# A change to a kernel

A Trainium2 kernel in Tile for eight cores. Each change is traced through the code before it is run; then its result is given, and at the end why.

## The inputs

From the reference program:

~~~python
D_MODEL = 1024
BATCH = 1
SEQ = 512
DEPTH = 2
DA_HEADS = 4
DA_QK_DIM = 64
DA_V_DIM = 2 * DA_QK_DIM
DA_WIDTH = DA_HEADS * DA_V_DIM
Q_BLOCK = 128
HG_HEADS = 4
HG_K = 128
HG_V = 128
HG_KW = HG_HEADS * HG_K
HG_WIDTH = HG_HEADS * HG_V
HG_CHUNK = 64
SG_GROUPS = 8
SG_CHUNK = 128
SG_WIDTH = D_MODEL
SG_GROUP_DIM = SG_WIDTH // SG_GROUPS
REL_BUCKETS = 32
REL_MAX_DIST = 128
D_FF = -(-8 * D_MODEL // (3 * 256)) * 256
N_EVEN = (DEPTH + 1) // 2
N_ODD = DEPTH // 2
EVEN_SPLITS = (DA_WIDTH, DA_WIDTH, DA_WIDTH, HG_KW, HG_KW, HG_KW, HG_WIDTH, HG_WIDTH)
EVEN_IN = sum(EVEN_SPLITS)
ODD_IN = 2 * SG_WIDTH
EPS = 1e-6
kernel_name = 'hybrid_diffattn_hgrn2_sgu_encoder'
_drawn_inputs = setup_float32
def setup_float32(seed: int = 0) -> dict:
    key = jax.random.key(0)
    ks = jax.random.split(key, 22)
    def nrm(k, shape, scale):
        return jax.random.normal(k, shape, jnp.float32) * scale
    return {
        'x': nrm(ks[0], (BATCH, SEQ, D_MODEL), 1.0),
        'rel_bias': nrm(ks[1], (REL_BUCKETS, DA_HEADS), 0.5),
        'norm_mix': 1.0 + nrm(ks[2], (DEPTH, D_MODEL), 0.02),
        'norm_ffn': 1.0 + nrm(ks[3], (DEPTH, D_MODEL), 0.02),
        'norm_final': 1.0 + nrm(ks[4], (D_MODEL,), 0.02),
        'w_in_even': nrm(ks[5], (N_EVEN, D_MODEL, EVEN_IN), D_MODEL ** -0.5),
        'w_out_even': nrm(ks[6], (N_EVEN, DA_WIDTH + HG_WIDTH, D_MODEL), (DA_WIDTH + HG_WIDTH) ** -0.5),
        'lambda_q1': nrm(ks[7], (N_EVEN, DA_QK_DIM), 0.1),
        'lambda_k1': nrm(ks[8], (N_EVEN, DA_QK_DIM), 0.1),
        'lambda_q2': nrm(ks[9], (N_EVEN, DA_QK_DIM), 0.1),
        'lambda_k2': nrm(ks[10], (N_EVEN, DA_QK_DIM), 0.1),
        'da_subln': 1.0 + nrm(ks[11], (N_EVEN, DA_V_DIM), 0.02),
        'hg_lb_fwd': nrm(ks[12], (N_EVEN, HG_KW), 0.1),
        'hg_lb_bwd': nrm(ks[13], (N_EVEN, HG_KW), 0.1),
        'hg_norm': 1.0 + nrm(ks[14], (N_EVEN, HG_V), 0.02),
        'w_in_odd': nrm(ks[15], (N_ODD, D_MODEL, ODD_IN), D_MODEL ** -0.5),
        'sg_norm': 1.0 + nrm(ks[16], (N_ODD, SG_WIDTH), 0.02),
        'sg_w': nrm(ks[17], (N_ODD, SG_GROUPS, SG_CHUNK, SG_CHUNK), SG_CHUNK ** -0.5),
        'sg_b': 1.0 + nrm(ks[18], (N_ODD, SG_GROUPS, SG_CHUNK), 0.1),
        'w_out_odd': nrm(ks[19], (N_ODD, SG_WIDTH, D_MODEL), SG_WIDTH ** -0.5),
        'w_ffn_in': nrm(ks[20], (DEPTH, D_MODEL, 2 * D_FF), D_MODEL ** -0.5),
        'w_ffn_out': nrm(ks[21], (DEPTH, D_FF, D_MODEL), D_FF ** -0.5),
    }
def setup_float32(seed=0):
    import zlib
    import numpy as np
    out = dict(_drawn_inputs(seed))
    spreads = {}
    factors = {'norm_ffn': 3.325,
     'norm_final': 23.544,
     'lambda_q2': 6.661,
     'lambda_k2': 8.0,
     'da_subln': 4.415,
     'hg_norm': 6.483,
     'sg_norm': 106.75,
     'lambda_q1': 64.0,
     'lambda_k1': 64.0,
     'sg_b': 21.487}
    for name, (base, spread) in spreads.items():
        noise = np.random.default_rng([zlib.crc32(name.encode()), seed]).standard_normal(out[name].shape)
        drawn = base * np.exp(spread * noise) if base else spread * noise
        out[name] = __import__('jax').numpy.asarray(drawn.astype(out[name].dtype))
    for name, factor in factors.items():
        out[name] = (out[name] * factor).astype(out[name].dtype)
    return out
def setup_inputs():
    return {k: jnp.asarray(v).astype(jnp.bfloat16) for k, v in setup_float32(0).items()}
~~~

## The kernel

This version passes the check below. Parts that the changes do not touch are left out, as marked.

~~~python
import contextlib
import numpy as np
import ml_dtypes
import concourse.bass as bass
from concourse import mybir
ALL = ("core_a", "core_b", "hbm")
BF = mybir.dt.bfloat16
F32 = mybir.dt.float32
ACT = mybir.ActivationFunctionType
OP = mybir.AluOpType
AX = mybir.AxisListType
G = [list(range(8))]
EPS = 1e-6
LEVELS = [64, 32, 16, 8, 4, 2, 1]
NL = 9 * 128
def input_shard_spec():
    return {
        "rel_bias": (None, ("core_a", "core_b")),
        "sg_w": (None, ALL, None, None),
        "sg_b": (None, ALL, None),
        "sg_norm": (None, ALL),
    }
def _bucket(rel):
    n = abs(rel)
    base = 16 if rel > 0 else 0
    if n < 8:
        return base + n
    for i, t in enumerate((12, 16, 23, 32, 46, 64, 91)):
        if n < t:
            return base + 8 + i
    return base + 15
def _scan_matrices():
    M = np.zeros((128, NL), np.float32)
    for li, B in enumerate(LEVELS):
        for t in range(128):
            mid = (t // (2 * B)) * 2 * B + B
            if t >= mid:
                M[mid:t + 1, li * 128 + t] = 1
            else:
                M[t + 1:mid, li * 128 + t] = 1
    for t in range(128):
# ... lines 42 to 44 left out
def _block_masks():
    m = np.zeros((128, 5, 32), np.float32)
    for li, B in enumerate((8, 4, 2, 1)):
        for j in range(128):
            for i in range(32):
                jj = j % 32
                if jj // (2 * B) == i // (2 * B) and (jj // B) % 2 == 0 and (i // B) % 2 == 1:
                    m[j, li, i] = 1
    for j in range(128):
        m[j, 4, j % 32] = 1
    return m
CW = NL + 160 + 768
SW = 128 + 128 + 64
def _constants():
    M = _scan_matrices()
# ... lines 60 to 62 left out
    K = _block_masks()
    Kr = K[::-1, :, ::-1]
    cb = np.zeros((8, 128, CW), np.float32)
    for c in range(8):
        cb[c, :, 0:NL] = M if c % 2 == 0 else Mr
        cb[c, :, NL:NL + 160] = (K if c % 2 == 0 else Kr).reshape(128, 160)
        for li, B in enumerate((64, 32, 16)):
            first = ((np.arange(128) // B) % 2 == 0).astype(np.float32)
            kf = first if c % 2 == 0 else 1 - first
            o = NL + 160 + li * 128
            cb[c, :, o:o + 128] = kf
# ... lines 74 to 90 left out
    for c in range(2):
        for d in range(5):
            for m in range(255):
                blk = 128 * (d - 1) * (1 if c % 2 == 0 else -1)
                oh[_bucket(blk + m - 127), c * 1280 + d * 256 + m] = 1
    bf = ml_dtypes.bfloat16
    return cb.astype(bf), cs.astype(bf), cf, oh.astype(bf)
def kernel(tc, ins, outs):
    nc = tc.nc
    PE, DVE, AC, POOL, SP = nc.tensor, nc.vector, nc.scalar, nc.gpsimd, nc.sync
    out = outs[0][0]
    cb_d, cs_d, cf_d, oh_d = (nc.inline_tensor(a, name=n) for a, n in zip(_constants(), ("k_cb", "k_cs", "k_cf", "k_oh")))
    pid = SP.partition_id()
    par = pid % 2
    head = pid // 2
    x = ins["x"][0]
    with contextlib.ExitStack() as st:
        sb = st.enter_context(tc.sbuf_pool(name="sb", bufs=1))
        wk = st.enter_context(tc.sbuf_pool(name="wk", bufs=2))
        bg = st.enter_context(tc.sbuf_pool(name="bg", bufs=8))
        pools = [tc.psum_pool(name="ps", bufs=5), tc.psum_pool(name="pp", bufs=3)]
        pools = [(p, p.__enter__()) for p in pools]
        ps, psd = pools[0][1], pools[1][1]
        def bank(name, dt=F32):
            return ps.tile([128, 512 if dt == F32 else 1024], dt, name=name, tag="ps")
        def bank2(name, dt=F32):
            return psd.tile([128, 512 if dt == F32 else 1024], dt, name=name, tag="pd")
        tc.keep_in_program_order(AC.preload_act_table_set("natural_log_exp_and_others"))
        cs = sb.tile([128, SW], BF, name="cs")
        AC.dma_start(out=cs[:], in_=cs_d[:, :])
        nrow0 = sb.tile([8, 128], BF, name="nrow0")
        POOL.dma_start(out=nrow0[:], in_=ins["norm_mix"][0].rearrange("(k p) -> k p", p=128))
        nrow = sb.tile([35, 128], BF, name="nrow")
        POOL.dma_start(out=nrow[0:16, :], in_=ins["norm_mix"][:, :].rearrange("l (k p) -> (l k) p", p=128))
        oh = sb.tile([32, 1280], BF, name="oh")
        rb = sb.tile([32, 1], BF, name="rb")
        POOL.dma_start(out=rb[:], in_=ins["rel_bias"][:, :])
        POOL.dma_start(out=nrow[16:32, :], in_=ins["norm_ffn"][:, :].rearrange("l (k p) -> (l k) p", p=128))
        POOL.dma_start(out=nrow[32:33, :], in_=ins["hg_norm"][:, :])
        POOL.dma_start(out=nrow[33:34, :], in_=ins["da_subln"][:, :])
        POOL.dma_start(out=nrow[34:35, :], in_=ins["sg_norm"][:, :])
        lamt = sb.tile([128, 4, 64], BF, name="lamt")
        for i, n in enumerate(("lambda_q1", "lambda_k1", "lambda_q2", "lambda_k2")):
            POOL.dma_start(out=lamt[:, i, :], in_=ins[n][0].partition_broadcast(128))
        xt = []
        xr = x.rearrange("(b p) d -> b p d", p=128)
        for a in range(4):
            t = [par * 3, par + 1, 2 - par, 3 - par * 3][a]
            xa = bg.tile([128, 1024], BF, name=f"x{a}", tag="ev")
            SP.dma_start(out=xa[:], in_=xr[bass.ds(t, 1)].squeeze(0))
            xt.append(xa[:])
        W = ins["w_in_even"][0].rearrange("(k p) n -> p k n", p=128)
        win = sb.tile([128, 8, 896], BF, name="win", tag="win")
        wtok, wch = win[:, :, 0:384], win[:, :, 384:896]
        def load_w(dst, off):
            SP.dma_start(out=dst, in_=W[:, :, bass.ds(off, 128)])
        cb = sb.tile([128, CW], BF, name="cb")
        cf = sb.tile([128, 258], F32, name="cf")
        load_w(wtok[:, :, 0:128], 2048 + par * 512 + head * 128)
        load_w(wch[:, :, 0:128], 1536 + head * 128)
        SP.dma_start(out=cb[:], in_=cb_d[bass.ds(pid, 1)].squeeze(0))
        load_w(wtok[:, :, 128:256], 3072 + head * 128)
        SP.dma_start(out=oh[:], in_=oh_d[:, bass.ds(par * 1280, 1280)])
        SP.dma_start(out=cf[:], in_=cf_d[bass.ds(pid, 1)].squeeze(0))
        load_w(wch[:, :, 128:256], 512 + head * 128)
        load_w(wch[:, :, 256:384], 0 + head * 128)
        load_w(wtok[:, :, 256:384], 1024 + head * 128)
        load_w(wch[:, :, 384:512], 3584 + head * 128)
        wfi = [None, None]
        def load_wfi(l, gate=None, part=(0, 2)):
            if wfi[l] is None:
                wfi[l] = sb.tile([128, 8, 704], BF, name=f"wfi{l}", tag=("wfi", "win")[l])
            w = wfi[l]
            Wf = ins["w_ffn_in"][l].rearrange("(k p) n -> p k n", p=128)
            for h in range(*part):
                if gate is not None:
                    tc.keep_in_program_order(POOL.tensor_copy(w[0:1, 0, 352 * h:352 * h + 1], gate))
                SP.dma_start(out=w[:, :, 352 * h:352 * h + 352], in_=Wf[:, :, bass.ds(pid * 352 + 2816 * h, 352)])
        wfo = [[None] * 3, [None] * 3]
        def load_wfo(l, c, gate=None, part=(0, 4)):
            m = 96 if c == 2 else 128
            if wfo[l][c] is None:
                wfo[l][c] = sb.tile([128, 8, 1024], BF, name=f"wfo{l}{c}", tag=f"wfo{c}")
            w = wfo[l][c]
            Wo = ins["w_ffn_out"][l].rearrange("(r f) n -> f r n", r=8)
            for q in range(*part):
                if gate is not None:
                    tc.keep_in_program_order(POOL.tensor_copy(w[0:1, 2 * q, 0:1], gate))
                SP.dma_start(out=w[0:m, 2 * q:2 * q + 2], in_=Wo[c * 128:c * 128 + m, 2 * q:2 * q + 2])
        MT = cb[:, 0:NL]
        masks = cb[:, NL:NL + 160].rearrange("p (l i) -> p l i", i=32)
        I, J = cs[:, 0:128], cs[:, 128:256]
# ... lines 183 to 187 left out
        nhalf = sb.tile([128, 64], F32, name="nhalf")
        DVE.memset(nhalf[:], -0.5)
        neg1 = sb.tile([128, 1], F32, name="neg1")
        DVE.memset(neg1[:], -1.0)
        ones128 = sb.tile([128, 128], BF, name="ones128")
        DVE.memset(ones128[:], 1.0)
        onesb = ones128[:, 0:1]
        one1 = sb.tile([1, 128], BF, name="one1")
        DVE.memset(one1[:], 1.0)
        def warm(n, r=1):
            w = bank("warm")
            rhs = ones128[:].unsqueeze(1).broadcast_to([128, r, 128])
            for i in range(n):
                tc.keep_in_program_order(PE.matmul(w[:, 0:128 * r].rearrange("p (r t) -> p r t", r=r), lhsT=ones128[:], rhs=rhs, start=True, stop=True))
        def rstd_of(ms, name, eps=True):
            w = ms.shape[-1]
            r = sb.tile([ms.shape[0], w], F32, name=name)
            if eps:
                POOL.tensor_scalar(r[:], ms, EPS, None, OP.add)
                ms = r[:]
            POOL.tensor_tensor(r[:], ms, nhalf[0:ms.shape[0], 0:w], OP.pow)
            return r
        epst = sb.tile([128, 1], F32, name="epst")
        DVE.memset(epst[:], EPS)
        def rstd_act(ms, out_, tmp):
            AC.activation(tmp, ms, ACT.Ln, bias=epst[0:ms.shape[0]])
            AC.activation(out_, tmp, ACT.Exp, scale=-0.5)
        def sig(dst, src, n, name, tag=None):
            e = wk.tile([128, n], BF, name=name + "e", tag="sge")
            AC.activation(e[:], src, ACT.Exp, scale=-1.0)
            DVE.tensor_scalar(e[:], e[:], 2.0 ** 63, None, OP.min)
            l = wk.tile([128, n], F32, name=name + "l", tag="sgl")
            AC.activation(l[:], e[:], ACT.Ln, bias=1.0)
            AC.activation(dst, l[:], ACT.Exp, scale=-1.0)
        warm(50)
        gT0 = sb.tile([128, 8], F32, name="gT0")
# ... lines 224 to 226 left out
        hnT = sb.tile([128, 8, 512], BF, name="hnT", tag="hn")
        ssx = sb.tile([128, 4], F32, name="ssx")
        for a in range(4):
            junk = wk.tile([128, 1024], BF, name="junk", tag="junk")
            if a % 2 == 0:
                AC.activation(junk[:], xt[a], ACT.Square, scale=1.0 / 32, accum_out=ssx[:, a:a + 1])
            else:
                DVE.scalar_tensor_tensor(junk[:], xt[a], 1.0 / 1024, xt[a], OP.mult, OP.mult, accum_out=ssx[:, a:a + 1])
            r = sb.tile([128, 2], F32, name=f"rx{a}")
            rstd_act(ssx[:, a:a + 1], r[:, 0:1], r[:, 1:2])
            dr = wk.tile([128, 128], BF, name="dr", tag="vn")
            AC.activation(dr[:], I, ACT.Copy, scale=r[:, 0:1])
            T = slice(a * 128, (a + 1) * 128)
            for h in range(2):
# ... lines 241 to 243 left out
                if h == 0:
                    DVE.tensor_tensor(hnT[:, 0:4, T], tp[:].rearrange("p (k t) -> p k t", k=4), gT0[:, 0:4].unsqueeze(2).broadcast_to([128, 4, 128]), OP.mult)
                else:
                    DVE.tensor_tensor(hnT[:, 4:6, T], tp[:, 0:256].rearrange("p (k t) -> p k t", k=2), gT0[:, 4:6].unsqueeze(2).broadcast_to([128, 2, 128]), OP.mult)
                    for k in range(2, 4):
                        AC.activation(hnT[:, 4 + k, T], tp[:, k * 128:(k + 1) * 128], ACT.Copy, scale=gT0[:, 4 + k:5 + k])
        kk = sb.tile([128, 4, 128], BF, name="kk")
        itok = sb.tile([128, 4, 128], BF, name="itok", tag="s6")
        vtok = sb.tile([128, 4, 128], BF, name="vtok", tag="s7")
        payA = sb.tile([128, 8, 4, 16], BF, name="payA")
        payB = sb.tile([128, 8, 4, 16], BF, name="payB")
# ... lines 255 to 259 left out
        def chan(lo, n, name):
            p = bank(name)
            for k in range(8):
                PE.matmul(p[:, 0:n], lhsT=wch[:, k, lo:lo + 128], rhs=hnT[:, k, 0:n], start=k == 0, stop=k == 7)
            return p
        def tok(lo, tiles, name):
            p = bank(name)
            for a in range(tiles):
                for k in range(8):
                    PE.matmul(p[:, a * 128:(a + 1) * 128], lhsT=hnT[:, k, a * 128:(a + 1) * 128], rhs=wtok[:, k, lo:lo + 128], start=k == 0, stop=k == 7)
            return p
        pq = chan(0, 512, "pq")
        ez = sb.tile([128, 512], BF, name="ez")
        lT = sb.tile([128, 4, 128], BF, name="lT", tag="s5")
        for u in range(2):
            U = slice(256 * u, 256 * u + 256)
# ... lines 276 to 278 left out
        gT = sb.tile([128, 35], F32, name="gT")
# ... lines 280 to 284 left out
        subc = sb.tile([128, 1], F32, name="subc")
        DVE.tensor_scalar(subc[:], gT[:, 33:34], 0.8, None, OP.mult)
        bd = nc.dram_tensor("bd_scr", [1408], BF)
        brow = sb.tile([1, 1408], BF, name="brow", tag="wfo2")
        POOL.memset(brow[:, 1280:1408], 0.0)
        for lo, hi in ((0, 512), (512, 1024), (1024, 1280)):
            pb = bank("pb")
            PE.matmul(pb[0:1, 0:hi - lo], lhsT=rb[:], rhs=oh[:, lo:hi], start=True, stop=True)
            DVE.tensor_copy(brow[:, lo:hi], pb[0:1, 0:hi - lo])
        SP.dma_start(out=bd[:], in_=brow[0])
        hank = sb.tile([128, 5, 128], BF, name="hank")
        bap = bd[:]
        hank_src = bass.AP(bap.tensor, bap.offset, [[1, 128], [256, 5], [1, 128]])
        SP.dma_start(out=hank[:], in_=hank_src)
        xown = sb.tile([128, 512], BF, name="xown")
        xo = x.rearrange("(b r p) (h f) -> r h b p f", b=4, p=16, h=2)
        for h in range(2):
            SP.dma_start(out=xown[64 * h:64 * h + 64, :], in_=xo[bass.ds(pid, 1)].squeeze(0)[h])
        woe = sb.tile([128, 8, 1024], BF, name="woe", tag="wo")
        for q in range(2):
            SP.dma_start(out=woe[:, 4 * q:4 * q + 4], in_=ins["w_out_even"][0].rearrange("(k p) n -> p k n", p=128)[:, 4 * q:4 * q + 4])
        load_wfi(0)
        wuv = sb.tile([128, 8, 256], BF, name="wuv")
        Wd = ins["w_in_odd"][0].rearrange("(k p) n -> p k n", p=128)
        load_wfo(0, 0)
        r4 = lambda t: t[:].rearrange("p (a i) -> p a i", a=4)
        qT = sb.tile([128, 512], BF, name="qT", tag="s0")
        dk = sb.tile([128, 512], BF, name="dk", tag="s1")
        dq = sb.tile([128, 256], BF, name="dq")
        E = sb.tile([128, 9, 4, 128], BF, name="E", tag="wfo1")
        def decays(c):
            for a in range(4):
                pd = bank2("pd")
                PE.matmul(pd[:, 0:384], lhsT=lT[:, a, :], rhs=MT[:, c * 384:(c + 1) * 384], start=True, stop=True)
                AC.activation(E[:, 3 * c:3 * c + 3, a, :], pd[:, 0:384].rearrange("p (l i) -> p l i", l=3), ACT.Exp, scale=-1.0)
        lz = wk.tile([128, 512], F32, name="lz", tag="sgl")
        AC.activation(lz[:], ez[:], ACT.Ln, bias=1.0)
        fz = wk.tile([128, 512], BF, name="fz", tag="sge")
# ... lines 323 to 325 left out
        kT = sb.tile([128, 512], BF, name="kT", tag="s2")
# ... lines 327 to 331 left out
        sq = wk.tile([128, 512], BF, name="sq", tag="act")
# ... lines 333 to 342 left out
        km = sb.tile([128, 3, 512], BF, name="km")
        qm = sb.tile([128, 3, 512], BF, name="qm")
        for m_, t_, h_ in ((km, kT, half_k), (qm, qT, half_q)):
            for l in (2, 0, 1):
                (POOL if l == 2 else DVE).tensor_tensor(m_[:, l].rearrange("p (a i) -> p a i", a=4), r4(t_), h_[:, l, :].unsqueeze(1).broadcast_to([128, 4, 128]), OP.mult)
        Kx = sb.tile([128, 8, 512], BF, name="Kx", tag="wfo2")
        Qx = sb.tile([128, 8, 512], BF, name="Qx")
# ... lines 350 to 355 left out
        DVE.tensor_tensor(Kx[:, 6], Ef[:, 6], kT[:], OP.mult)
        POOL.tensor_tensor(Kx[:, 7], Ef[:, 8], kT[:], OP.mult)
        DVE.tensor_tensor(Qx[:, 6], Ef[:, 6], qT[:], OP.mult)
        POOL.tensor_tensor(Qx[:, 7], Ef[:, 7], qT[:], OP.mult)
        xk = lambda l, a: Kx[:, l, a * 128:(a + 1) * 128]
        xq = lambda l, a: Qx[:, l, a * 128:(a + 1) * 128]
        T32 = sb.tile([128, 4], F32, name="T32")
        DVE.tensor_scalar(T32[:], E[:, 7, :, 127], m0, None, OP.mult)
        DVE.scalar_tensor_tensor(T32[:], E[:, 7, :, 0], m1, T32[:], OP.mult, OP.add)
        QX = sb.tile([128, 3, 128], BF, name="QX")
# ... lines 366 to 368 left out
        attT = sb.tile([128, 4, 128], BF, name="attT")
# ... lines 370 to 379 left out
        for qa in range(2):
            es, rs = [], []
            ess.append((es, rs))
            for s in range(2):
                pss = bank("pss")
                P = slice(64 * s, 64 * s + 64)
                PE.matmul(pss[:], lhsT=dq[P, qa * 128:(qa + 1) * 128], rhs=dk[P, :], start=True, stop=False)
                PE.matmul(pss[:], lhsT=J, rhs=hank[:, 1 - qa:5 - qa, :], start=False, stop=True)
                nm = sb.tile([128, 1], F32, name=f"nm{qa}{s}")
                DVE.tensor_reduce(nm[:], pss[:], AX.X, OP.max, negate=True)
                e = wk.tile([128, 512], BF, name=f"e{s}", tag=("hi", "lo")[s])
                sm = sb.tile([128, 1], F32, name=f"sm{qa}{s}")
                AC.activation(e[:], pss[:], ACT.Exp, bias=nm[:], accum_out=sm[:])
                r = sb.tile([128, 1], F32, name=f"r{qa}{s}")
# ... lines 394 to 396 left out
        attc = sb.tile([128, 6, 128], BF, name="attc")
        PAIRS = [(0, 1), (0, 2), (0, 3), (1, 2), (1, 3), (2, 3)]
        rhsq = {(0, 1): xq(7, 1), (0, 2): QX[:, 0, :], (0, 3): QX[:, 1, :], (1, 2): xq(7, 2), (1, 3): QX[:, 2, :], (2, 3): xq(7, 3)}
        msk = sb.tile([128, 5, 4, 32], BF, name="msk")
        for l0, l1 in ((4, 5), (0, 4)):
# ... lines 402 to 404 left out
            for lv in range(l0, l1):
                for a in range(4):
                    for q in range(4):
                        s1 = slice(a * 128 + 32 * q, a * 128 + 32 * q + 32)
                        s2 = slice(32 * q, 32 * q + 32)
                        L, R = (kT[:, s1], qT[:, s1]) if lv == 4 else (Kx[:, 3 + lv, s1], Qx[:, 3 + lv, s1])
# ... lines 411 to 421 left out
        sg = wk.tile([128, 256], BF, name="sg", tag="xc")
# ... lines 423 to 425 left out
        le = sb.tile([128, 2, 64], F32, name="le")
        POOL.tensor_tensor(le[:, 0], lamt[:, 0], lamt[:, 1], OP.mult)
        POOL.tensor_tensor(le[:, 1], lamt[:, 2], lamt[:, 3], OP.mult)
        ls = sb.tile([128, 2], F32, name="ls")
        DVE.tensor_reduce(ls[:], le[:], AX.X, OP.add)
        lx = sb.tile([128, 2], F32, name="lx")
        AC.activation(lx[:], ls[:], ACT.Exp)
        nlam = sb.tile([128, 1], F32, name="nlam")
        DVE.scalar_tensor_tensor(nlam[:], lx[:, 1:2], -0.2, lx[:, 0:1], OP.add, OP.subtract)
        pTs = []
        for qa in range(2):
            es, rs = ess[qa]
            c2 = sb.tile([128, 1], F32, name=f"c2{qa}")
            DVE.tensor_tensor(c2[:], rs[1][:], nlam[:], OP.mult)
            dg = wk.tile([128, 2, 128], BF, name="dg", tag="vn")
# ... lines 441 to 446 left out
            pT = wk.tile([128, 4, 128], BF, name="pT", tag="pT")
            pTs.append(pT)
            for h in range(2):
                H = slice(2 * h, 2 * h + 2)
                src = tp[:].rearrange("p (k q) -> p k q", k=4)[:, H]
                if h == 0:
                    DVE.tensor_copy(pT[:, H], src)
                else:
                    AC.activation(pT[:, H], src, ACT.Copy)
        pa4 = pat[:].rearrange("p (a i) -> p a i", a=4)
# ... lines 457 to 479 left out
        gA = sb.tile([128, 8, 4, 16], BF, name="gA")
        gB = sb.tile([128, 8, 4, 16], BF, name="gB")
        fl = lambda t: t[:].rearrange("p R b t -> p R (b t)")
        with tc.collective(replica_groups=G, shared_outs=[gA[:], gB[:]], sems=2) as cc:
            ra, rb_ = cc.sems
            i1 = cc.remote_dma_broadcast_einops(fl(gB), fl(payB), remote_sem=rb_, rearrange="R p S f -> S p R f")
            i2 = cc.remote_dma_broadcast_einops(fl(gA), fl(payA), remote_sem=ra, rearrange="R p S f -> S p R f")
            cc.wait_inc(rb_, i1, acquire=[gB[:]])
            cc.wait_inc(ra, i2, acquire=[gA[:]])
        oT = sb.tile([128, 8, 64], BF, name="oT")
        b4 = lambda ap: ap.rearrange("p h (b t) -> p h b t", b=4)
        def rev(ap):
            d = [list(e) for e in ap.ap]
            st_, n = d[2]
            d[2] = [-st_, n]
            return bass.AP(ap.tensor, ap.offset + st_ * (n - 1), d)
        ob = sb.tile([128, 4, 64], BF, name="ob")
        og = sb.tile([128, 4, 64], BF, name="og")
        oa = sb.tile([128, 4, 64], BF, name="oa")
        sqo = wk.tile([128, 512], BF, name="sqo", tag="act")
# ... lines 500 to 512 left out
        rso = wk.tile([128, 512], F32, name="rso", tag="ft")
        rsb = wk.tile([128, 512], BF, name="rsb", tag="xc")
        for u, src, gc in ((1, og, hgc), (0, oa, subc[:])):
            U = slice(256 * u, 256 * u + 256)
# ... lines 517 to 520 left out
        def proj_begin(res):
            ps_ = [bank("op0"), bank("op1")]
            for u in range(2):
                for i, r in enumerate(res):
                    PE.matmul(ps_[u][:, 0:256], lhsT=I, rhs=r[:, 256 * u:256 * u + 256], start=i == 0, stop=False, skip_group_check=True)
            return ps_
        def proj_steps(p, steps, last, after0=None, between=None):
            n = len(steps)
            def one(i, u):
                l, w = steps[i]
                for h in range(2):
                    PE.matmul(p[u][64 * h:64 * h + 64, 0:256], lhsT=l, rhs=w[:, 512 * h + 256 * u:512 * h + 256 * u + 256], start=False, stop=last and i == n - 1, skip_group_check=True)
            if last:
                for u in range(2):
                    for i in range(n):
                        one(i, u)
                        if u == 1 and i == n // 2 - 1 and between is not None:
                            between()
                    if u == 0 and after0 is not None:
                        after0()
            else:
                for i in range(n):
                    for u in range(2):
                        one(i, u)
        def square_sum(p, name):
            junk = wk.tile([128, 512], BF, name=name + "j", tag="junk")
            s = sb.tile([128, 2], F32, name=name + "s")
            for u in range(2):
                AC.activation(junk[:, 256 * u:256 * u + 256], p[u][:, 0:256], ACT.Square, scale=1.0 / 32, accum_out=s[:, u:u + 1])
            pp = bank("rpp")
            for u in range(2):
                PE.matmul(pp[:, 0:1], lhsT=foldp, rhs=s[:, u:u + 1], start=u == 0, stop=u == 1)
            return pp[:, 0:1]
        class Spread:
            def __init__(self, p, name, g):
                self.p, self.name, self.gv = p, name, g.rearrange("p (h j) -> p j h", h=2)
                self.hi = wk.tile([128, 512], BF, name=name + "hi", tag="hi")
                self.lo = wk.tile([128, 512], BF, name=name + "lo", tag="lo")
                self.mine = wk.tile([128, 4, 128], BF, name=name + "m", tag="mine")
            def evac(self, u):
                for j in (2 * u, 2 * u + 1):
                    c0 = 128 * (j % 2)
                    DVE.tensor_copy(self.hi[:, 128 * j:128 * j + 128], self.p[u][:, c0:c0 + 128])
            def turn(self, u):
                ptr = bank(f"gt{u}", BF)
                for j in (2 * u, 2 * u + 1):
                    c0 = 128 * (j % 2)
                    PE.transpose(ptr[:, c0:c0 + 128], self.hi[:, 128 * j:128 * j + 128], I)
                for j in (2 * u, 2 * u + 1):
                    c0 = 128 * (j % 2)
                    DVE.tensor_tensor(self.mine[:, j, :].rearrange("p (h t) -> p h t", h=2), ptr[:, c0:c0 + 128].rearrange("p (h t) -> p h t", h=2), self.gv[:, j, :].unsqueeze(2).broadcast_to([128, 2, 64]), OP.mult)
            def send(self):
                name, mine = self.name, self.mine
                self.evac(1)
                self.turn(1)
                ev = [bg.tile([128, 8, 128], BF, name=f"{name}e{q}", tag="ev") for q in range(4)]
                with tc.collective(replica_groups=G, shared_outs=[e[:] for e in ev], sems=4) as cc:
                    incs = []
                    for q in range(4):
                        incs.append(cc.remote_dma_broadcast_einops(ev[q][:], mine[:, q, :], remote_sem=cc.sems[q], repeat="R p f -> S p R f"))
                    for q in range(4):
                        cc.wait_inc(cc.sems[q], incs[q], acquire=[ev[q][:]])
                pp = square_sum(self.p, name)
                s2 = sb.tile([128, 1], F32, name=name + "q")
                DVE.tensor_scalar(s2[:], pp, EPS, None, OP.add)
                self.r1 = rstd_of(s2[:], name + "t", eps=False)
                warm(5, 4)
                for u in range(2):
                    U = slice(256 * u, 256 * u + 256)
                    DVE.tensor_tensor(self.lo[:, U], self.p[u][:, 0:256], self.hi[:, U], OP.subtract)
                self.ev = ev
                return (self.hi, self.lo), ev
            def send_rstd(self):
                name = self.name
                sd = sb.tile([64, 64], F32, name=name + "sd")
                DVE.tensor_scalar(sd[:], fold[0:64], self.r1[0:64], None, OP.mult)
                pp = bank("npp")
                PE.matmul(pp[:, 0:64], lhsT=onesf[0:64], rhs=sd[:], start=True, stop=True)
                r = sb.tile([128, 64], F32, name=name + "r")
                DVE.tensor_copy(r[:], pp[:, 0:64])
                ra = sb.tile([128, 8, 64], F32, name=name + "ra", tag="ra")
                with tc.collective(replica_groups=G, shared_outs=[ra[:]], sems=1) as cc:
                    inc = cc.remote_dma_broadcast_einops(ra[:], r[:], remote_sem=cc.sems[0], repeat="R p f -> S p R f")
                    cc.wait_inc(cc.sems[0], inc, acquire=[ra[:]])
                return ra, r[0:1, 0:1]
        def proj_spread(p, steps, name, g):
            sp = Spread(p, name, g)
            proj_steps(p, steps, True, after0=lambda: sp.evac(0), between=lambda: sp.turn(0))
            return sp
        def piece(ev, j, h):
            return ev[j][:, :, 64 * h:64 * h + 64]
        woo = [None]
        def load_woo(q, gate):
            if q == 0:
                woo[0] = sb.tile([128, 8, 1024], BF, name="woo", tag="wo")
            tc.keep_in_program_order(POOL.tensor_copy(woo[0][0:1, 4 * q, 0:1], gate))
            SP.dma_start(out=woo[0][:, 4 * q:4 * q + 4], in_=ins["w_out_odd"][0].rearrange("(k p) n -> p k n", p=128)[:, 4 * q:4 * q + 4])
        def ffn(l, sp, nxt):
            res, ev = sp.send()
            banks = [bank(f"f{i}") for i in range(6)]
            def fin_mm(js):
                for c in range(3):
                    m = 96 if c == 2 else 128
                    for gu in range(2):
                        for j in js:
                            for h in range(2):
                                PE.matmul(banks[2 * c + gu][0:m, :].rearrange("m (R t) -> m R t", R=8), lhsT=wfi[l][:, j + 4 * h, 352 * gu + 128 * c:352 * gu + 128 * c + m], rhs=piece(ev, j, h), start=j == 0 and h == 0, stop=j == 3 and h == 1)
            fin_mm((0,))
            ra, g0 = sp.send_rstd()
            if l == 0:
                load_wfo(0, 1, gate=g0, part=(3, 4))
                load_wfo(0, 2, gate=g0)
                for o in (128, 0):
                    tc.keep_in_program_order(POOL.tensor_copy(wuv[0:1, 0, o:o + 1], g0))
                    SP.dma_start(out=wuv[:, :, o:o + 128], in_=Wd[:, :, bass.ds(pid * 128 + 8 * o, 128)])
            else:
                load_wfo(1, 0, gate=g0, part=(3, 4))
                load_wfo(1, 1, gate=g0)
                load_wfo(1, 2, gate=g0, part=(0, 2))
            fin_mm((1, 2, 3))
            raf = ra[:].rearrange("p R t -> p (R t)")
            p = None
            for c in range(3):
                m = 96 if c == 2 else 128
                pg, pu = banks[2 * c], banks[2 * c + 1]
                t = wk.tile([128, 512], F32, name="ft", tag="ft")
                DVE.tensor_tensor(t[0:m, :], pg[0:m, :], raf[0:m, :], OP.mult)
                sl = wk.tile([128, 512], F32, name="sl", tag="sl")
                AC.activation(sl[0:m, :], t[0:m, :], ACT.Silu)
                DVE.tensor_tensor(sl[0:m, :], sl[0:m, :], raf[0:m, :], OP.mult)
                act = wk.tile([128, 512], BF, name="act", tag="act")
                DVE.tensor_tensor(act[0:m, :], pu[0:m, :], sl[0:m, :], OP.mult)
                ga = sb.tile([128, 8, 64], BF, name=f"ga{c}", tag=f"s{5 + c}")
                with tc.collective(replica_groups=G, shared_outs=[ga[0:m]], sems=1) as cc:
                    (recv,) = cc.sems
                    inc = cc.remote_dma_broadcast_einops(ga[0:m], act[0:m, :].rearrange("p (R t) -> p R t", R=8), remote_sem=recv, rearrange="R p S f -> S p R f")
                    cc.wait_inc(recv, inc, acquire=[ga[0:m]])
                if c == 0:
                    p = proj_begin(res)
                if c == 0 and l == 0:
                    load_woo(0, act[0:1, 0:1])
                if c == 2 and l == 0:
                    load_wfo(1, 0, gate=act[0:1, 0:1], part=(0, 2))
                if c == 1 and l == 1:
                    load_wfo(1, 2, gate=act[0:1, 0:1], part=(2, 4))
                steps = [(ga[0:m, R, :], wfo[l][c][0:m, R, :]) for R in range(8)]
                if c < 2:
                    proj_steps(p, steps, False)
                elif nxt is not None:
                    return proj_spread(p, steps, *nxt)
                else:
                    proj_steps(p, steps, True)
            return p
        sgw = sb.tile([128, 128], BF, name="sgw")
        POOL.dma_start(out=sgw[:], in_=ins["sg_w"][0, 0])
        sgb = sb.tile([1, 128], BF, name="sgb")
        POOL.dma_start(out=sgb[:], in_=ins["sg_b"][0])
        gfin = sb.tile([128, 512], BF, name="gfin")
        for h in range(2):
            POOL.dma_start(out=gfin[64 * h:64 * h + 64, :], in_=ins["norm_final"][512 * h:512 * h + 512].partition_broadcast(64))
        load_wfo(0, 1, gate=payA[0:1, 0, 0, 0:1], part=(0, 3))
        p = proj_begin([xown])
        sp = proj_spread(p, [(oT[:, k, :], woe[:, k, :]) for k in (4, 5, 6, 7, 0, 1, 2, 3)], "fa_", gffn[0])
        sp = ffn(0, sp, ("od_", gmix1))
        swT = sb.tile([128, 128], BF, name="swT")
        pt = bank("psw", BF)
        PE.transpose(pt[:, 0:128], sgw[:], I)
        DVE.tensor_copy(swT[:], pt[:, 0:128])
        res, ev = sp.send()
        nat = lambda ap: ap.rearrange("p R (b t) -> p b R t", b=4)
        N4 = lambda ap: ap.rearrange("p (b R t) -> p b R t", b=4, R=8)
        pvv, puu = bank("pvv"), bank("puu")
        for v, j in ((1, 0), (0, 0), (1, 1), (1, 2), (1, 3), (0, 1), (0, 2), (0, 3)):
            for h in range(2):
                PE.matmul(N4((puu, pvv)[v][:]), lhsT=wuv[:, j + 4 * h, 128 * v:128 * v + 128], rhs=nat(piece(ev, j, h)), start=j == 0 and h == 0, stop=j == 3 and h == 1)
        ra, g0 = sp.send_rstd()
        load_woo(1, g0)
        vT = sb.tile([128, 512], BF, name="vT", tag="s0")
        uT = sb.tile([128, 512], BF, name="uT", tag="s1")
        vr_ = wk.tile([128, 512], F32, name="vr_", tag="ft")
        ur_ = wk.tile([128, 512], F32, name="ur_", tag="ft")
        DVE.tensor_tensor(N4(vr_[:]), N4(pvv[:]), nat(ra[:]), OP.mult)
        AC.activation(vT[:], vr_[:], ACT.Gelu)
        vq = wk.tile([128, 512], BF, name="vq", tag="hn")
        DVE.tensor_tensor(vq[:], vT[:], vT[:], OP.mult)
        vts = wk.tile([128, 512], BF, name="vts", tag="xc")
        DVE.tensor_scalar(vts[:], vT[:], gT[:, 34:35], None, OP.mult)
        pss_ = bank("pvs")
        for b in range(4):
            PE.matmul(pss_[:, b:b + 1], lhsT=vq[:, b * 128:(b + 1) * 128], rhs=onesb, start=True, stop=True)
        vss = sb.tile([128, 4], F32, name="vss")
        DVE.tensor_copy(vss[:], pss_[:, 0:4])
        pvt = bank("pvt", BF)
        for b in range(4):
            PE.transpose(pvt[:, b * 128:(b + 1) * 128], vts[:, b * 128:(b + 1) * 128], I)
        warm(7, 4)
        vg = sb.tile([128, 4, 128], BF, name="vg", tag="s2")
        DVE.tensor_copy(vg[:], pvt[:, 0:512].rearrange("p (b c) -> p b c", b=4))
        DVE.tensor_tensor(N4(ur_[:]), N4(puu[:]), nat(ra[:]), OP.mult)
        AC.activation(uT[:], ur_[:], ACT.Gelu)
        tc.keep_in_program_order(AC.preload_act_table_set("natural_log_exp_and_others"))
        vsa = sb.tile([128, 8, 4], F32, name="vsa")
        with tc.collective(replica_groups=G, shared_outs=[vsa[:]], sems=1) as cc:
            (recv,) = cc.sems
            inc = cc.remote_dma_broadcast_einops(vsa[:], vss[:], remote_sem=recv, repeat="R p f -> S p R f")
            cc.wait_inc(recv, inc, acquire=[vsa[:]])
        load_wfi(1, gate=vss[0:1, 0:1], part=(0, 1))
        vs1 = sb.tile([128, 4], F32, name="vs1")
        DVE.tensor_reduce(vs1[:], vsa[:].rearrange("p R b -> p b R"), AX.X, OP.add)
        vr = sb.tile([128, 4], F32, name="vr")
        AC.activation(vs1[:], vs1[:], ACT.Ln, scale=1.0 / 1024, bias=epst[:])
        AC.activation(vr[:], vs1[:], ACT.Exp, scale=-0.5)
        pgt = bank("pgate")
        PE.matmul(pgt[:].rearrange("c (b p) -> c b p", b=4), lhsT=one1[:, 0:128], rhs=sgb[:].unsqueeze(1).broadcast_to([1, 4, 128]), start=True, stop=False, skip_group_check=True)
        for b in range(4):
            vn = wk.tile([128, 128], BF, name="vn", tag="vn")
            DVE.tensor_scalar(vn[:], vg[:, b, :], vr[:, b:b + 1], None, OP.mult)
            PE.matmul(pgt[:, b * 128:(b + 1) * 128], lhsT=vn[:], rhs=swT[:], start=False, stop=b == 3, skip_group_check=True)
        warm(6, 4)
        gpay = sb.tile([128, 8, 64], BF, name="gpay", tag="s3")
        DVE.tensor_tensor(nat(gpay[:]), N4(pgt[:]), N4(uT[:]), OP.mult)
        ggot = sb.tile([128, 8, 64], BF, name="ggot", tag="s4")
        with tc.collective(replica_groups=G, shared_outs=[ggot[:]], sems=1) as cc:
            (recv,) = cc.sems
            inc = cc.remote_dma_broadcast_einops(ggot[:], gpay[:], remote_sem=recv, rearrange="R p S f -> S p R f")
            cc.wait_inc(recv, inc, acquire=[ggot[:]])
        load_wfi(1, gate=gpay[0:1, 0, 0:1], part=(1, 2))
        load_wfo(1, 0, gate=gpay[0:1, 0, 0:1], part=(2, 3))
        p = proj_begin(res)
        sp = proj_spread(p, [(ggot[:, k, :], woo[0][:, k, :]) for k in range(8)], "fb_", gffn[1])
        p = ffn(1, sp, None)
        tc.keep_in_program_order(AC.preload_act_table_set("natural_log_exp_and_others"))
        pp = square_sum(p, "fin")
        pgf = wk.tile([128, 512], F32, name="pgf", tag="ft")
        for u in range(2):
            U = slice(256 * u, 256 * u + 256)
            DVE.tensor_tensor(pgf[:, U], p[u][:, 0:256], gfin[:, U], OP.mult)
        r = sb.tile([128, 2], F32, name="fr")
        rstd_act(pp, r[:, 0:1], r[:, 1:2])
        hn = wk.tile([128, 512], BF, name="hnf", tag="hi")
        fin = sb.tile([128, 8, 512], BF, name="fin", tag="hn")
        ov = out.rearrange("(b R p) (h f) -> h b p R f", b=4, R=8, h=2)
        with tc.collective(replica_groups=G, shared_outs=[fin[0:64], fin[64:128]], sems=2) as cc:
            incs = []
            for h in range(2):
                H = slice(64 * h, 64 * h + 64)
                if h == 0:
                    DVE.tensor_scalar(hn[H], pgf[H], r[H, 0:1], None, OP.mult)
                else:
                    AC.activation(hn[H], pgf[H], ACT.Copy, scale=r[H, 0:1])
                incs.append(cc.remote_dma_broadcast_einops(fin[H], hn[H], remote_sem=cc.sems[h], repeat="R p f -> S p R f"))
            for h in range(2):
                cc.wait_inc(cc.sems[h], incs[h], acquire=[fin[64 * h:64 * h + 64]])
        for h in range(2):
            for b in range(4):
                r0 = 64 * h + 16 * b
                (SP, AC)[b % 2].dma_start(out=ov[h, b], in_=fin[r0:r0 + 16])
~~~

## The check

Each version is built for the chip and then run in the instruction-level simulator with its race detector on. The run must end, and the outputs must be finite and agree with the reference within bounds. A version can fail by a data race, a semaphore race, a deadlock, NaN or inf, wrong values, a read of memory that it has not written, or a refusal by the build. The simulator fills memory that was never written with NaN and refuses most reads of bytes that still belong to an earlier tile. Tile gives a tile its slot at its first write; tiles of one tag take their slots in the order in which the code first writes them, while other ready work may be reordered; a deadlock over slots is found when the kernel is built. The race detector takes semaphore waits and drains, with what follows from them, as order. Queue order serves between TensorE's matmuls and transposes, except in the row-tile case below; on another engine it does not order a compute instruction's write after an earlier compute instruction's read, whatever the distance. It also counts as data races, when nothing orders them, two engines on one PSUM bank and 32-partition quadrant, reads included; two matmuls from different row tiles of one tiling mode into one bank and quadrant; and two Pool instructions in which different Q7 cores both read or both write the same 16 partitions, the cores being counted from each operand's start partition. A wait on an engine's compute instruction covers its earlier compute instructions. Most reads of SBUF or PSUM bytes last written under another tensor's name are refused, padding included.

## Change 1, to the kernel above

~~~diff
--- before.py
+++ after.py
@@ -615,29 +615,24 @@
                 woo[0] = sb.tile([128, 8, 1024], BF, name="woo", tag="wo")
             tc.keep_in_program_order(POOL.tensor_copy(woo[0][0:1, 4 * q, 0:1], gate))
             SP.dma_start(out=woo[0][:, 4 * q:4 * q + 4], in_=ins["w_out_odd"][0].rearrange("(k p) n -> p k n", p=128)[:, 4 * q:4 * q + 4])
+        def load_wuv(o, gate):
+            tc.keep_in_program_order(POOL.tensor_copy(wuv[0:1, 0, o:o + 1], gate))
+            SP.dma_start(out=wuv[:, :, o:o + 128], in_=Wd[:, :, bass.ds(pid * 128 + 8 * o, 128)])
         def ffn(l, sp, nxt):
             res, ev = sp.send()
             banks = [bank(f"f{i}") for i in range(6)]
-            def fin_mm(js):
-                for c in range(3):
-                    m = 96 if c == 2 else 128
+            for c in range(3):
+                m = 96 if c == 2 else 128
+                for j in range(4):
                     for gu in range(2):
-                        for j in js:
-                            for h in range(2):
-                                PE.matmul(banks[2 * c + gu][0:m, :].rearrange("m (R t) -> m R t", R=8), lhsT=wfi[l][:, j + 4 * h, 352 * gu + 128 * c:352 * gu + 128 * c + m], rhs=piece(ev, j, h), start=j == 0 and h == 0, stop=j == 3 and h == 1)
-            fin_mm((0,))
-            ra, g0 = sp.send_rstd()
+                        for h in range(2):
+                            PE.matmul(banks[2 * c + gu][0:m, :].rearrange("m (R t) -> m R t", R=8), lhsT=wfi[l][:, j + 4 * h, 352 * gu + 128 * c:352 * gu + 128 * c + m], rhs=piece(ev, j, h), start=j == 0 and h == 0, stop=j == 3 and h == 1)
+                    if c == 0 and j == 0:
+                        ra, g0 = sp.send_rstd()
             if l == 0:
-                load_wfo(0, 1, gate=g0, part=(3, 4))
                 load_wfo(0, 2, gate=g0)
-                for o in (128, 0):
-                    tc.keep_in_program_order(POOL.tensor_copy(wuv[0:1, 0, o:o + 1], g0))
-                    SP.dma_start(out=wuv[:, :, o:o + 128], in_=Wd[:, :, bass.ds(pid * 128 + 8 * o, 128)])
             else:
-                load_wfo(1, 0, gate=g0, part=(3, 4))
-                load_wfo(1, 1, gate=g0)
-                load_wfo(1, 2, gate=g0, part=(0, 2))
-            fin_mm((1, 2, 3))
+                load_wfo(1, 1, gate=g0, part=(1, 3))
             raf = ra[:].rearrange("p R t -> p (R t)")
             p = None
             for c in range(3):
@@ -645,11 +640,23 @@
                 pg, pu = banks[2 * c], banks[2 * c + 1]
                 t = wk.tile([128, 512], F32, name="ft", tag="ft")
                 DVE.tensor_tensor(t[0:m, :], pg[0:m, :], raf[0:m, :], OP.mult)
-                sl = wk.tile([128, 512], F32, name="sl", tag="sl")
+                sl = wk.tile([128, 512], BF, name="sl", tag="sl")
                 AC.activation(sl[0:m, :], t[0:m, :], ACT.Silu)
-                DVE.tensor_tensor(sl[0:m, :], sl[0:m, :], raf[0:m, :], OP.mult)
+                tu = wk.tile([128, 512], BF, name="tu", tag="tu")
+                DVE.tensor_tensor(tu[0:m, :], pu[0:m, :], raf[0:m, :], OP.mult)
                 act = wk.tile([128, 512], BF, name="act", tag="act")
-                DVE.tensor_tensor(act[0:m, :], pu[0:m, :], sl[0:m, :], OP.mult)
+                DVE.tensor_tensor(act[0:m, :], tu[0:m, :], sl[0:m, :], OP.mult)
+                ga_ = act[0:1, 0:1]
+                if l == 0 and c == 0:
+                    load_wfo(0, 1, gate=ga_, part=(3, 4))
+                    load_wuv(128, ga_)
+                elif l == 0 and c == 1:
+                    load_woo(0, ga_)
+                elif l == 1 and c == 0:
+                    load_wfo(1, 1, gate=ga_, part=(3, 4))
+                    load_wfo(1, 2, gate=ga_, part=(0, 2))
+                elif l == 1 and c == 1:
+                    load_wfo(1, 2, gate=ga_, part=(2, 4))
                 ga = sb.tile([128, 8, 64], BF, name=f"ga{c}", tag=f"s{5 + c}")
                 with tc.collective(replica_groups=G, shared_outs=[ga[0:m]], sems=1) as cc:
                     (recv,) = cc.sems
@@ -657,12 +664,9 @@
                     cc.wait_inc(recv, inc, acquire=[ga[0:m]])
                 if c == 0:
                     p = proj_begin(res)
-                if c == 0 and l == 0:
-                    load_woo(0, act[0:1, 0:1])
-                if c == 2 and l == 0:
-                    load_wfo(1, 0, gate=act[0:1, 0:1], part=(0, 2))
-                if c == 1 and l == 1:
-                    load_wfo(1, 2, gate=act[0:1, 0:1], part=(2, 4))
+                if l == 0 and c == 2:
+                    load_wuv(0, ga_)
+                    load_wfo(1, 0, gate=ga_, part=(0, 2))
                 steps = [(ga[0:m, R, :], wfo[l][c][0:m, R, :]) for R in range(8)]
                 if c < 2:
                     proj_steps(p, steps, False)
@@ -691,10 +695,12 @@
         N4 = lambda ap: ap.rearrange("p (b R t) -> p b R t", b=4, R=8)
         pvv, puu = bank("pvv"), bank("puu")
         for v, j in ((1, 0), (0, 0), (1, 1), (1, 2), (1, 3), (0, 1), (0, 2), (0, 3)):
+            if v and j == 1:
+                ra, g0 = sp.send_rstd()
+                load_woo(1, g0)
+                load_wfo(1, 0, gate=g0, part=(2, 4))
             for h in range(2):
                 PE.matmul(N4((puu, pvv)[v][:]), lhsT=wuv[:, j + 4 * h, 128 * v:128 * v + 128], rhs=nat(piece(ev, j, h)), start=j == 0 and h == 0, stop=j == 3 and h == 1)
-        ra, g0 = sp.send_rstd()
-        load_woo(1, g0)
         vT = sb.tile([128, 512], BF, name="vT", tag="s0")
         uT = sb.tile([128, 512], BF, name="uT", tag="s1")
         vr_ = wk.tile([128, 512], F32, name="vr_", tag="ft")
@@ -719,12 +725,12 @@
         DVE.tensor_tensor(N4(ur_[:]), N4(puu[:]), nat(ra[:]), OP.mult)
         AC.activation(uT[:], ur_[:], ACT.Gelu)
         tc.keep_in_program_order(AC.preload_act_table_set("natural_log_exp_and_others"))
+        load_wfi(1, gate=vss[0:1, 0:1], part=(0, 1))
         vsa = sb.tile([128, 8, 4], F32, name="vsa")
         with tc.collective(replica_groups=G, shared_outs=[vsa[:]], sems=1) as cc:
             (recv,) = cc.sems
             inc = cc.remote_dma_broadcast_einops(vsa[:], vss[:], remote_sem=recv, repeat="R p f -> S p R f")
             cc.wait_inc(recv, inc, acquire=[vsa[:]])
-        load_wfi(1, gate=vss[0:1, 0:1], part=(0, 1))
         vs1 = sb.tile([128, 4], F32, name="vs1")
         DVE.tensor_reduce(vs1[:], vsa[:].rearrange("p R b -> p b R"), AX.X, OP.add)
         vr = sb.tile([128, 4], F32, name="vr")
@@ -739,13 +745,13 @@
         warm(6, 4)
         gpay = sb.tile([128, 8, 64], BF, name="gpay", tag="s3")
         DVE.tensor_tensor(nat(gpay[:]), N4(pgt[:]), N4(uT[:]), OP.mult)
+        load_wfi(1, gate=gpay[0:1, 0, 0:1], part=(1, 2))
+        load_wfo(1, 1, gate=gpay[0:1, 0, 0:1], part=(0, 1))
         ggot = sb.tile([128, 8, 64], BF, name="ggot", tag="s4")
         with tc.collective(replica_groups=G, shared_outs=[ggot[:]], sems=1) as cc:
             (recv,) = cc.sems
             inc = cc.remote_dma_broadcast_einops(ggot[:], gpay[:], remote_sem=recv, rearrange="R p S f -> S p R f")
             cc.wait_inc(recv, inc, acquire=[ggot[:]])
-        load_wfi(1, gate=gpay[0:1, 0, 0:1], part=(1, 2))
-        load_wfo(1, 0, gate=gpay[0:1, 0, 0:1], part=(2, 3))
         p = proj_begin(res)
         sp = proj_spread(p, [(ggot[:, k, :], woo[0][:, k, :]) for k in range(8)], "fb_", gffn[1])
         p = ffn(1, sp, None)
~~~

### Trace

1. The diff, hunk by hunk.
 - H1: adds the `load_wuv(o, gate)` helper (a one-element POOL copy, then a load of half of `wuv`).
 - H2: `ffn` loses `fin_mm`; matmuls on `f0`..`f5` now run c, j, gu, h, with `sp.send_rstd()` after c=0, j=0. Gated loads under `g0` shrink.
 - H3: `sl` becomes BF; new tile `tu` (wk, tag `tu`, BF [128,512]); `act = tu*sl`; loads gated by `ga_ = act[0:1, 0:1]` go before the collective.
 - H4: the old act-gated loads go; at l=0, c=2 come `load_wuv(0, ga_)` and `load_wfo(1, 0, part=(0, 2))`.
 - H5: `send_rstd` moves inside the odd layer's matmul loop, with `load_woo(1, g0)` and new `load_wfo(1, 0, part=(2, 4))`.
 - H6: the `wfi[1]` half-0 load moves before the `vsa` collective.
 - H7: the half-1 load moves before the `ggot` collective; `load_wfo(1, 1, part=(0, 1))` replaces `load_wfo(1, 0, part=(2, 3))`.

2. H1: does the helper load the same bytes as the removed loop? The source column is `pid * 128 + 8 * o`: o=128 gives pid*128+1024, o=0 gives pid*128, as in the removed lines. The copy writes row 0, column o, which the DMA `wuv[:, :, o:o + 128]` overwrites. `wuv` and `Wd` are assigned earlier in the same function. The halves are loaded at l=0 c=0 (o=128) and c=2 (o=0), both before the odd loop reads `wuv[:, ..., 128 * v:...]`. Tile tracks the write-read edge, so the matmul v=0, j=0 waits for the second load.

3. H2, accumulation groups. Does interleaving gu inside j break a group? For c=0 the order is j=0: f0 h0 (start), f0 h1, f1 h0 (start), f1 h1; then send_rstd; then j=1 and so on to j=3, h=1 (stop). The last pair is f5, j=3. Each `banks[2*c+gu]` is its own 2 KiB bank: 512 fp32 columns, 128 or 96 partitions. The PSUM page states that `first_mm` clears only the bank containing the output, so f1's start leaves f0's bits alone. The `npp` matmul with start=True between j=0 and j=1 lands in another live tile's bank. All eight (j,h) products are still added once; j + 4h covers 0..7.

4. H2, PSUM slots. First writes used to be f0..f5, npp, op0, op1; now f0, f1, npp, f2..f5, op0, op1. The lines that set the later pool depth are left out. Could the new order need more slots? Formerly six f banks were live when npp was first written, before any f bank was read. Now only two are live at npp. npp is freed by `DVE.tensor_copy(r[:], pp[:, 0:64])`, which depends only on `self.r1` and npp. The highest later demand is f0..f5 plus op0, op1, at most as before; f0 and f1 are freed by `t` and `tu` of c=0, which need f0, f1 and `ra`. Could PE wait on a slot that needs a later PE instruction? f2 may take npp's or an old op bank: the old op bank is freed by the Square activations and the `lo` subtraction, whose PE inputs (`rpp`) were issued in `send()` before f0. No cycle appears.

5. H2, names. `ra, g0` are set in the branch c == 0 and j == 0, met once, before the `if l == 0` that uses g0. The second `for c` loop reuses the name c harmlessly.

6. H3, operands and arithmetic. Old: act = pu·(silu(pg·r)·r). New: tu = pu·r, act = tu·silu(pg·r). The product is the same; bf16 rounding of `sl` and `tu` adds errors near 2^-9 relative, comparable with the rounding of act itself. `tu` takes one PSUM and one SBUF input on VectorE, and writes SBUF; the PSUM page allows one PSUM tensor input. `act` takes two SBUF inputs, both starting at partition 0, so the different-quadrant case does not arise. For c=2 everything is limited to 0:96, written before being read.

7. H3, space. Visible `sl`: 2048 B × 2 bufs becomes 1024 B × 2; `tu` adds 1024 B × 2. Net zero on the printed lines.

8. H3, slot rotation. c=2's act needs c=0's act released: at l=0 its readers are the c=0 remote DMA and the POOL gates of `load_wfo(0, 1...)` and `load_wuv(128)`. Those gates need no later event. `tu` and `sl` have only the DVE product as reader. Does a new DVE write of tu race the old read on the queue? Tile emits the WAR dependency from its access history.

9. Coverage of weights.
 - `wfo[0][1]`: (0,3) early, (3,4) at c=0; read at c=1. `wfo[0][2]`: all four under g0.
 - `wfo[1][0]`: (0,2) at l=0 c=2, (2,4) in the odd layer: q = 0,1,2,3. The removed (2,3) and (3,4) are thus covered.
 - `wfo[1][1]`: (0,1) at gpay, (1,3) under g0, (3,4) at c=0: complete before c=1 reads.
 - `wfo[1][2]`: (0,2) at c=0, (2,4) at c=1, before c=2 reads.
 - `woo`: q=0 at l=0 c=1, creating the tile; q=1 in the odd layer. `wfi[1]`: halves 0 and 1, each once, before `ffn(1)`.
 No R plane is left unwritten.

10. Slots of those weights: could a gate copy on POOL block a collective that it needs? `wfo[1][0]` waits for PE's reads of `wfo[0][0]` at c=0, which need the ga0 collective; its gate is written at c=2 after the c=2 collective, so both earlier collectives stand ahead of it. `wfo[1][1]` at gpay waits for l=0 c=1 reads, which precede the whole odd layer. `wfo[1][2]` waits for l=0 c=2 reads, also past. `woo` q=0 waits for `woe`'s reads in the first projection, complete before `fa_` send's data exist. The `win` slot of `wfi[1]` was last read as `wch`/`wtok`. Each gate now before a collective waits only on the local `act`, `vss` or `gpay`, which that send needs anyway. Peers delay but form no cycle.

11. H5: `if v and j == 1` holds at the third pair (1,1) only; (0,1) has v=0. So one `send_rstd` runs, and `ra` exists before `vr_` reads it. Bank order remains pvv, puu, npp. PE's (0,0) before it waits on the second `wuv` load, gated by ffn(0)'s act at c=2, which is already produced. Collective order is still send, rstd, vsa, ggot on every core, with no `pid` branch. `ra` has one slot; its old readers (`t`, `tu` in ffn 0) precede the `od_` send through act and the projection, and the new `tu` read is a tracked access.

12. H6/H7: `vss` and `gpay` are written in full before their gates read them. POOL copies share partition 0, hence Q7 core 0. All gate sources are SBUF, so the GpSimd PSUM ban is not met.

13. Weighing: no lost load, changed sum or wait cycle was found. The riskiest new access is POOL's early `wfo[1][1]` write at gpay over `wfo[0][1]`; it is closed by the c=1 `proj_steps` of `ffn(0)` finishing before the odd layer's input exists, with Tile's slot release. The extra bf16 rounding is the remaining small risk. The forecast is a pass.

Verdict before the run: it passes the check (chance of passing: 91 in 100).

### Result

The version passed the check.

## Why change 1 passed

A near version read memory that it had not written, or went out of bounds:

~~~text
concourse.bass_interp.WorkerFailure: Worker process crashed during simulation: 1 (exit code 1), 2 (exit code 1), 3 (exit code 1), 4 (exit code 1), 5 (exit code 1), 6 (exit code 1), 7 (exit code 1), 8 (exit code 1)
Worker 1 raised RuntimeError: Attempt to read data for sbuf tensor wfo01_917 (id: 115) accessed memory that's uninitialized
(The other workers' errors are in this exception's `raised`, and on stderr.)
~~~

From that version to this one:

~~~diff
--- before.py
+++ after.py
@@ -616,4 +616,7 @@
             tc.keep_in_program_order(POOL.tensor_copy(woo[0][0:1, 4 * q, 0:1], gate))
             SP.dma_start(out=woo[0][:, 4 * q:4 * q + 4], in_=ins["w_out_odd"][0].rearrange("(k p) n -> p k n", p=128)[:, 4 * q:4 * q + 4])
+        def load_wuv(o, gate):
+            tc.keep_in_program_order(POOL.tensor_copy(wuv[0:1, 0, o:o + 1], gate))
+            SP.dma_start(out=wuv[:, :, o:o + 128], in_=Wd[:, :, bass.ds(pid * 128 + 8 * o, 128)])
         def ffn(l, sp, nxt):
             res, ev = sp.send()
@@ -646,7 +649,6 @@
                 ga_ = act[0:1, 0:1]
                 if l == 0 and c == 0:
-                    for o in (128, 0):
-                        tc.keep_in_program_order(POOL.tensor_copy(wuv[0:1, 0, o:o + 1], ga_))
-                        SP.dma_start(out=wuv[:, :, o:o + 128], in_=Wd[:, :, bass.ds(pid * 128 + 8 * o, 128)])
+                    load_wfo(0, 1, gate=ga_, part=(3, 4))
+                    load_wuv(128, ga_)
                 elif l == 0 and c == 1:
                     load_woo(0, ga_)
@@ -664,5 +666,6 @@
                     p = proj_begin(res)
                 if l == 0 and c == 2:
-                    load_wfo(1, 0, gate=ga_, part=(0, 3))
+                    load_wuv(0, ga_)
+                    load_wfo(1, 0, gate=ga_, part=(0, 2))
                 steps = [(ga[0:m, R, :], wfo[l][c][0:m, R, :]) for R in range(8)]
                 if c < 2:
@@ -696,5 +699,5 @@
                 ra, g0 = sp.send_rstd()
                 load_woo(1, g0)
-                load_wfo(1, 0, gate=g0, part=(3, 4))
+                load_wfo(1, 0, gate=g0, part=(2, 4))
             for h in range(2):
                 PE.matmul(N4((puu, pvv)[v][:]), lhsT=wuv[:, j + 4 * h, 128 * v:128 * v + 128], rhs=nat(piece(ev, j, h)), start=j == 0 and h == 0, stop=j == 3 and h == 1)
~~~

The easiest place to break was the last quarter of `wfo[0][1]`. The early load is `load_wfo(0, 1, gate=payA[0:1, 0, 0, 0:1], part=(0, 3))`, which fills R planes 0 to 5. Planes 6 and 7 belong to q=3. The change deletes `load_wfo(0, 1, gate=g0, part=(3, 4))`, and the kernel stays right because `load_wfo(0, 1, gate=ga_, part=(3, 4))` takes its place at `l == 0 and c == 0`. The c=1 steps then read `wfo[l][c][0:m, R, :]` for R 0 to 7.

The near version's c == 0 branch loaded only the two halves of `wuv`, so nothing wrote planes 6 and 7. Its message names `wfo01_917`, the tile named `wfo01`, as uninitialized. The message does not name the reader; it is likely the R=6 matmul at l=0, c=1. The check's rule on never-written memory decides the case.

The other moved quarters also add up: `wfo[1][0]` is (0,2) and (2,4), `wfo[1][1]` is (0,1), (1,3) and (3,4), `wfo[1][2]` is (0,2) and (2,4). The `fin_mm` reordering keeps one start, eight products and one stop per bank.

On a chip. No chip run of this version is shown, and a pass in the simulator leaves that open.

The trace in hindsight. The forecast was right. Step 9 decided it by counting the quarters.

Step 4, "whose PE inputs (`rpp`)": the Squares and the `lo` subtraction read `p[u]`; `rpp` is written after the Squares.

Step 10, "complete before `fa_` send's data exist": `turn(0)` fills `mine` j=0, 1 after four of the eight u=1 steps, so `woe` reads for i=4 to 7 come later. The gate at c=1 is later still, so the close stands. Also step 10, "waits only on the local `act`, `vss` or `gpay`": the gate copy also waits for its target's slot, as the step itself lists.

Step 4 rested on a left-out pool depth; the pass settles that no slot deadlock arises and that the extra bf16 rounding stays within bounds here.

To carry over. When a change redistributes partial loads of a weight tile over several call sites, add up the `part` ranges per tile, and check that they cover every plane that a later matmul reads.
